# A change to a kernel

A Trainium2 kernel in raw Bass. Each change is traced through the code before it is run; then its result is given, and at the end why.

## The inputs

From the reference program:

~~~python
D_MODEL = 2048
BATCH = 1
SEQ = 256
DEPTH = 1
D_MIX = D_MODEL
D_CONV = D_MIX // 2
CONV_GROUPS = 16
CONV_WIDTH = 3
D_MLSTM = D_MIX - D_CONV
MLSTM_HEADS = 4
MLSTM_HEAD_DIM = D_MLSTM // MLSTM_HEADS
MLSTM_CHUNK = 64
N_KEYS = 128
N_EXPERTS = N_KEYS * N_KEYS
PEER_HEADS = 8
PEER_TOPK = 16
D_KEY = 256
PEER_BLOCK = 128
EPS = 1e-6
D_IN_PROJ = 3 * D_CONV + 4 * D_MLSTM + 2 * MLSTM_HEADS
kernel_name = "hymba_conv_mlstm_peer_layer"
_drawn_inputs = setup_inputs
def setup_inputs(seed: int = 0) -> dict:
    key = jax.random.key(seed)
    ks = jax.random.split(key, 16)
    f32 = jnp.float32
    nrm = lambda k, shape, s: jax.random.normal(k, shape, f32) * s
    x = jax.random.normal(ks[0], (BATCH, SEQ, D_MODEL), f32)
    norm_mix_g = 1.0 + nrm(ks[1], (DEPTH, D_MODEL), 0.02)
    w_in = nrm(ks[2], (DEPTH, D_MODEL, D_IN_PROJ), D_MODEL ** -0.5)
    b_igate = nrm(ks[3], (DEPTH, MLSTM_HEADS), 0.1)
    b_fgate = jnp.linspace(3.0, 6.0, MLSTM_HEADS, dtype=f32)[None, :] + nrm(ks[4], (DEPTH, MLSTM_HEADS), 0.1)
    conv_w = nrm(ks[5], (DEPTH, CONV_WIDTH, D_CONV), CONV_WIDTH ** -0.5)
    mlstm_norm_g = 1.0 + nrm(ks[6], (DEPTH, D_MLSTM), 0.02)
    w_out = nrm(ks[7], (DEPTH, D_MIX, D_MODEL), D_MIX ** -0.5)
    norm_ffn_g = 1.0 + nrm(ks[8], (DEPTH, D_MODEL), 0.02)
    w_query = nrm(ks[9], (DEPTH, D_MODEL, PEER_HEADS * D_KEY), D_MODEL ** -0.5)
    sub_keys_1 = nrm(ks[10], (DEPTH, N_KEYS, D_KEY // 2), (D_KEY // 2) ** -0.5)
    sub_keys_2 = nrm(ks[11], (DEPTH, N_KEYS, D_KEY // 2), (D_KEY // 2) ** -0.5)
    expert_u = nrm(ks[12], (DEPTH, N_EXPERTS, D_MODEL), D_MODEL ** -0.5)
    expert_v = nrm(ks[13], (DEPTH, N_EXPERTS, D_MODEL), PEER_HEADS ** -0.5)
    norm_final_g = 1.0 + nrm(ks[14], (D_MODEL,), 0.02)
    return {"x": x, "norm_mix_g": norm_mix_g, "w_in": w_in, "b_igate": b_igate,
            "b_fgate": b_fgate, "conv_w": conv_w, "mlstm_norm_g": mlstm_norm_g,
            "w_out": w_out, "norm_ffn_g": norm_ffn_g, "w_query": w_query,
            "sub_keys_1": sub_keys_1, "sub_keys_2": sub_keys_2, "expert_u": expert_u,
            "expert_v": expert_v, "norm_final_g": norm_final_g}
def setup_inputs(seed=0):
    import zlib
    import numpy as np
    out = dict(_drawn_inputs(seed))
    spreads = {}
    factors = {'b_igate': 200.0, 'mlstm_norm_g': 11.384, 'norm_final_g': 21.516, 'norm_ffn_g': 11.915}
    for name, (base, spread) in spreads.items():
        noise = np.random.default_rng([zlib.crc32(name.encode()), seed]).standard_normal(out[name].shape)
        drawn = base * np.exp(spread * noise) if base else spread * noise
        out[name] = __import__('jax').numpy.asarray(drawn.astype(out[name].dtype))
    for name, factor in factors.items():
        out[name] = (out[name] * factor).astype(out[name].dtype)
    return out
~~~

## The kernel

This version passes the check below. Parts that the changes do not touch are left out, as marked.

~~~python
from contextlib import ExitStack
import concourse.bass as bass
from concourse import mybir
ALU = mybir.AluOpType
ACT = mybir.ActivationFunctionType
AX_X = mybir.AxisListType.X
F32 = mybir.dt.float32
F32R = mybir.dt.float32r
BF16 = mybir.dt.bfloat16
U32 = mybir.dt.uint32
P = 128
EPS = 1e-6
LOWEST = -3.4028234663852886e38
def hybrid_layer(nc, x, norm_mix_g, w_in, b_igate, b_fgate, conv_w, mlstm_norm_g, w_out, norm_ffn_g,
                 w_query, sub_keys_1, sub_keys_2, expert_u, expert_v, norm_final_g, out):
    T, D = x.shape[1], x.shape[2]
    TT = T // P
    C = D // P
# ... lines 19 to 23 left out
    NE = expert_u.shape[1]
    TILES = NE // P
# ... lines 26 to 28 left out
    UW = 1024
    UC = UW // P
    GATES = 2 * NH
    assert (T, D, TILES, PICKS, NK, DK) == (256, 2048, 128, 128, 128, 128) and DC == DM == UW
    RAWS = 4
    GU = 2
# ... lines 35 to 40 left out
    PASSES = NIN + 4
    NPU = GU + C * PASSES
    NUU = 2 * TILES
    TB = T // 4
    PICK_TILES, GATE_TILES = 26, TB // 2
    REST0 = PICK_TILES + GATE_TILES
    REST = TILES - REST0
# ... lines 48 to 51 left out
    def slot_of(n):
        return n % RAWS
    def landed_at(n):
        return 16 * (n // RAWS + 1)
# ... lines 56 to 74 left out
    with ExitStack() as ctx:
        def sb(name, shape, dt=F32):
            return ctx.enter_context(nc.sbuf_tensor(name, shape, dt))
        def sem(name):
            return ctx.enter_context(nc.semaphore(name))
        x_kept = nc.dram_tensor("x_kept", (2, D, T), F32, kind="Internal").ap()
        x1_kept = nc.dram_tensor("x1_kept", (P, TT * D), F32, kind="Internal").ap()
        A = sb("A", [P, TILES * T])
# ... lines 83 to 87 left out
        raw = sb("raw", [P, RAWS, UW])
        xh3 = x_hi[:, :].rearrange("p (c t) -> p c t", t=T)
        xl3 = x_lo[:, :].rearrange("p (c t) -> p c t", t=T)
        v_hi = x_hi[:, :].rearrange("p (s n) -> p s n", n=UW)
        v_lo = x_lo[:, :].rearrange("p (s n) -> p s n", n=UW)
        a_hi = w_hi[:, :, 0:T]
        a_lo = w_lo[:, :, 0:T]
        ident = sb("ident", [P, P])
# ... lines 96 to 102 left out
        act_out = sb("act_out", [P, 2, T])
        COLS = 2 * C + UC + 3 * UC
        bias_i = sb("bias_i", [NH, 1])
        bias_f = sb("bias_f", [NH, 1])
        stat = sb("stat", [P, 64])
        ssq = sb("ssq", [P, 8])
# ... lines 109 to 118 left out
        x_res = work(TT * D).rearrange("p (a d) -> p a d", a=TT)
# ... lines 120 to 127 left out
        col_rows = work(P)[0:COLS, :]
        cols = work(COLS)
# ... lines 130 to 176 left out
        total = A[:, at:at + TT * PH]
        at += TT * PH
        rest = A[:, at:at + 2 * T].rearrange("p (s t) -> p s t", s=2)
        at += 2 * T
        assert at <= NIN * UC * T and PICK_TILES * T <= 8192
# ... lines 182 to 187 stand in the diff
        chunks16 = flat.rearrange("p (c t) -> p c t", t=T)
        natural = flat.rearrange("p (a d) -> p a d", a=TT)
# ... lines 190 to 196 stand in the diff
                                                         sem("root_done"), sem("rstd_done"))
# ... lines 198 to 203 stand in the diff
        gates_out, gate_step_pe, gate_step_act, gate_step_dve = (
            sem("gates_out"), sem("gate_step_pe"), sem("gate_step_act"), sem("gate_step_dve"))
        v_turned, v_ready, qk_done, expo_in, expo_out, sw_half, sw_ready, pv_done = (
            sem("v_turned"), sem("v_ready"), sem("qk_done"), sem("expo_in"), sem("expo_out"),
            sem("sw_half"), sem("sw_ready"), sem("pv_done"))
        den_ready, h_scaled, h_squared, h_rstd, h_ready, h_turned = (
            sem("den_ready"), sem("h_scaled"), sem("h_squared"), sem("h_rstd"), sem("h_ready"), sem("h_turned"))
        h_out, conv_step, mix_ready = sem("h_out"), sem("conv_step"), sem("mix_ready")
        mixo_turned, x1_ready, x1_stored = sem("mixo_turned"), sem("x1_ready"), sem("x1_stored")
        keys_turned, keysT_ready, s_done, s_copied = (sem("keys_turned"), sem("keysT_ready"),
                                                      sem("s_done"), sem("s_copied"))
        top_step, soft_in, soft_out, found_ready, found_turned, picks_ready = (
            sem("top_step"), sem("soft_in"), sem("soft_out"), sem("found_ready"), sem("found_turned"),
            sem("picks_ready"))
        hot_i_ready, hot_j_ready, hot_ready, parts_ready, gate_block, gate_applied = (
            sem("hot_i_ready"), sem("hot_j_ready"), sem("hot_ready"), sem("parts_ready"), sem("gate_block"),
            sem("gate_applied"))
        tile_landed = [sem(f"tile_landed{i}") for i in range(2)]
        dve_turned, ones_set, cand_used = sem("dve_turned"), sem("ones_set"), sem("cand_used")
        x_kept_sem, x_ordered = sem("x_kept_sem"), [sem(f"x_ordered{i}") for i in range(2)]
        u_turned, uh_split, ul_split, u_done, gelu_done, gated = (
# ... lines 225 to 232 stand in the diff
        MS, ROOT, INV, TMP = (stat[:, TT * i:TT * (i + 1)] for i in range(4))
        HN = TT * NH
        NQ, DEN, HSS, HMS, HROOT, HINV, HTMP = (stat[:, 8 + HN * i:8 + HN * (i + 1)] for i in range(7))
        NSQ = (2, 3, 2)
        SQ_PARTS = (((0, UW), (UW, 2 * UW)), ((0, UW), (UW, UW + 512), (UW + 512, 2 * UW)), ((0, UW), (UW, 2 * UW)))
        SQ0 = (0, NSQ[0] * TT, (NSQ[0] + NSQ[1]) * TT)
        sums = lambda r: ssq[:, 0:TT * NSQ[r]].rearrange("p (a n) -> p a n", a=TT)
        with nc.Block() as block:
            @block.sync
            def _(sp):
# ... lines 243 to 246 left out
                for n in range(GU):
                    sp.dma_start(raw[:, slot_of(n), :].rearrange("p (k m) -> p k m", m=P),
                                 gate_cols[:, n * UC:(n + 1) * UC, :]).then_inc(raw_landed[slot_of(n)], 16)
                for p in range(PASSES):
                    w = pass_weights(p)
                    def load(k, j):
                        sp.dma_start(raw[:, slot_of(unit0(p) + j), :], w[:, k, :])\
                            .then_inc(raw_landed[slot_of(unit0(p) + j)], 16)
                    for j in range(RAWS):
                        if unit0(p) + j >= RAWS:
                            sp.wait_ge(lo_split, unit0(p) + j - RAWS + 1)
                        load(j, j)
                    with sp.Fori(1, C // RAWS) as it:
                        for j in range(RAWS):
                            sp.wait_ge(lo_split, it * RAWS + (unit0(p) + j - RAWS + 1))
                            load(bass.ds(it * RAWS + j, 1), j)
                def load_tile(s, i):
                    sp.dma_start(raw_tile[:, s, :], u_rows[:, i, :]).then_inc(tile_landed[s], 16)
# ... lines 265 to 268 left out
                for i in range(2):
                    sp.wait_ge(lo_split, NPU - 2 + 2 * i)
                    load_tile(tile_slot(i), i)
                with sp.Fori(1, REST0 // 2) as it:
                    for i in range(2):
                        sp.wait_ge(u_turned, it * 4 + (2 * i - 2))
                        load_tile(tile_slot(i), bass.ds(it * 2 + i, 1))
# ... lines 276 to 282 stand in the diff
                    for n, xx in enumerate((xh3, xl3)):
                        for b in range(B4):
                            sp.dma_start(xx[b * Q32:(b + 1) * Q32, cs, :].bitcast(F32),
                                         x_kept[n].rearrange("(b c q) t -> b q c t", b=B4, q=Q32)[b, :, cs, :])\
                                .then_inc(x_ordered[half], 16)
                with sp.Fori(1, REST // 2) as it:
                    for i in range(2):
                        sp.wait_ge(dve_turned, it * 4 + (2 * i - 2))
# ... lines 291 to 295 left out
                for n in range(RAWS):
                    sp.wait_ge(dve_turned, 2 * REST - (2 if n < 2 else 0))
                    sp.dma_start(raw[:, slot_of(NPU + n), :], v_rows[:, n // 2, (n % 2) * UW:(n % 2 + 1) * UW])\
                        .then_inc(raw_landed[slot_of(NPU + n)], 16)
                with sp.Fori(1, NUU // RAWS) as it:
                    for j in range(RAWS):
                        sp.wait_ge(vl_split, it * RAWS + (j - RAWS + 1))
# ... lines 303 to 311 stand in the diff
            @block.gpsimd
            def _(pool):
                def first_part(b, tokens, made, free):
                    pool.wait_ge(hot_j_ready, made)
                    if free is not None:
                        pool.wait_ge(gate_block, free)
                    nc.gpsimd.tensor_tensor(hot[:, b, 1, :, :], hot_j[:, :, :],
                                            picks[:, 2, tokens].unsqueeze(2).broadcast_to([P, 4, P]), ALU.mult)                        .then_inc(hot_ready, 1)
                def gelu_to_A(i, b, ready):
                    pool.wait_ge(gelu_done, ready)
                    nc.gpsimd.tensor_tensor(A3[:, i, :], act_out[:, b, :], A3[:, i, :], ALU.mult).then_inc(gated, 1)
                pool.memset(ident[:, :], 0.0).then_inc(constants, 1)
# ... lines 324 to 332 left out
                    pool.affine_select(out=causal[:, c0:c0 + P], in_=causal[:, c0:c0 + P], compare_op=ALU.is_ge,
                                       fill=0.0, base=0, pattern=[[1, P]], channel_multiplier=-1)\
                        .then_inc(masks, 1)
# ... lines 336 to 346 stand in the diff
                pool.wait_ge(cand_used, 1)
                pool.memset(cand, 1.0).then_inc(ones_set, 1)
                pool.wait_ge(picks_ready, 1)
                first_part(0, slice(0, 4), 1, None)
                for a, b in ((8192, NIN * UC * T), (NIN * UC * T + 2 * TT * D + TT * PH * 256, WORK_END)):
                    pool.memset(A[:, a:b], 1.0).then_inc(ones_set, 1)
                for g in range(1, 4):
                    first_part(g % 2, slice(4 * g, 4 * g + 4), g + 1, g - 1 if g >= 2 else None)
                with pool.Fori(1, TB // 4) as it:
                    for j in range(4):
                        first_part(j % 2, bass.ds(it * 16 + 4 * j, 4), it * 4 + (j + 1), it * 4 + (j - 1))
                pool.wait_ge(gate_applied, TB)
                with pool.Fori(0, REST // 2) as it:
                    gelu_to_A(bass.ds(it * 2 + (REST0 - 1), 1), 1, it * 2 + REST0)
# ... lines 361 to 375 stand in the diff
                        elif c == UC:
                            pe.wait_ge(scaled, 3 * round_no + TT + 1)
                            pe.wait_ge(scaled_act, round_no + 1)
                        elif c == C - 2 and round_no == NORM_MIX:
                            pe.wait_ge(cols_ready, 1)
# ... lines 381 to 385 left out
                def project(p, k0=0, k1=C):
                    acc = flat[:, half_of(p) * 2048:(half_of(p) + 1) * 2048]
                    def unit(u_wait, k, j, first):
# ... lines 389 to 414 left out
                for n in range(GU):
                    pe.wait_ge(lo_split, n + 1)
                    pe.wait_ge(lo_taken, (UC + 2, C)[n])
# ... lines 418 to 428 left out
                def turn_v(a):
                    for c in range(UC):
                        last = nc.tensor.transpose(flat[:, UW + c * P:UW + (c + 1) * P],
                                                   proj["v"][:, c, a * P:(a + 1) * P], ident[:, :])
                    last.then_inc(v_turned, 1)
                pe.wait_ge(pass_out, CX)
                for a in range(TT):
# ... lines 436 to 441 stand in the diff
                for g in range(2):
                    for a in range(TT):
                        last = nc.tensor.transpose(ps[0:NH, 1, g * T + a * P:g * T + (a + 1) * P],
                                                   gate_nat[:, a, g * NH:(g + 1) * NH], ident[:, :])
                last.then_inc(gate_step_pe, 1)
# ... lines 447 to 452 stand in the diff
                pe.wait_ge(pass_out, CC)
                pe.wait_ge(gate_step_dve, 11)
                pe.wait_ge(masks, 5)
                for h in HEADS:
                    last = nc.tensor.matmul(ps[:, 4 + h // 2, (h % 2) * T:(h % 2 + 1) * T], select[0:NH, h, :],
# ... lines 458 to 537 left out
                pe.wait_ge(keys_landed, 32)
# ... lines 539 to 553 left out
                def turn_unit(j, landed, free):
# ... lines 555 to 557 left out
                    if free is not None:
                        pe.wait_ge(ul_split, free)
                    o = (j % 2) * UW
                    for c in range(UC):
# ... lines 562 to 574 stand in the diff
                    last.then_inc(u_done, 1)
                def turn_and_score(j, it, u0):
                    turn_unit(j, it * 16 + tile_landed_at(u0 // 2 + j // 2), it * 4 + (u0 + j - 1))
                    score_unit((j - 1) % 4, it * 4 + (u0 + j),
# ... lines 579 to 601 left out
                def gate_tokens(b, made, applied):
# ... lines 603 to 605 left out
                    if applied is not None:
                        pe.wait_ge(gate_applied, applied)
# ... lines 608 to 613 left out
                def gate_body(it, first):
                    for j in range(4):
                        turn_and_score(j, it, 2 * PICK_TILES)
                        if not (first and j == 0):
                            if first and j == 1:
                                pe.wait_ge(picks_ready, 1)
                            gate_tokens((j - 1) % 2, it * 4 + j, None if first and j < 3 else it * 4 + (j - 2))
# ... lines 621 to 644 stand in the diff
                                last = nc.tensor.matmul(
                                    ps[:, a * 4 + half * 2 + q, :], aa[:, s, a * P:(a + 1) * P],
                                    vv[:, v, q * 512:(q + 1) * 512], start=first and n == 0, stop=False,
# ... lines 648 to 653 stand in the diff
                        sum_unit(j, it * RAWS + (j + 1), it * 2 + (j // 2 + 1), False)
            @block.scalar
            def _(act):
                row = 0
# ... lines 658 to 664 stand in the diff
                def squares(src, junk, r, a, n):
# ... lines 666 to 671 stand in the diff
                def scale_last(r):
                    act.wait_ge(inv_ready, r + 1)
                    nc.scalar.activation(xs[:, TT - 1, UW:2 * UW], x_res[:, TT - 1, UW:2 * UW], ACT.Copy,
                                         scale=INV[:, TT - 1:TT]).then_inc(scaled_act, 1)
                def take_hi(gain, round_no):
                    for c in range(C):
                        if c % 2 == 0:
                            act.wait_ge(turned, C // 2 * round_no + c // 2 + 1)
                        nc.scalar.activation(xh3[:, c, :], chunks16[:, c, :], ACT.Copy, scale=gain[:, c:c + 1])\
                            .then_inc(hi_taken, 1)
                def hi_unit(u_landed, j, free, n0):
                    act.wait_ge(raw_landed[slot_of(n0 + j)], u_landed)
                    if free is not None:
                        act.wait_ge(unit_done, free)
                    nc.scalar.activation(w_hi[:, (n0 + j) % 2, :], raw[:, slot_of(n0 + j), :], ACT.Copy)\
                        .then_inc(hi_split, 1)
                def evacuate_half(p, q, dst, scale=1.0, func=ACT.Copy, done=None):
                    act.wait_ge(unit_done, unit0(p) + C)
# ... lines 690 to 699 left out
                def pass_hi_first(p):
                    for j in range(RAWS):
                        n = unit0(p) + j
                        hi_unit(landed_at(n), j, n - 1 if n >= 2 else None, unit0(p))
                def pass_hi_rest(p):
                    with act.Fori(1, C // RAWS) as it:
# ... lines 706 to 718 stand in the diff
                    hi_unit(landed_at(n), n, None, 0)
                take_hi(g_mix, NORM_MIX)
                for p in range(CX):
                    pass_hi_first(p)
                    if p == 0:
                        act.wait_ge(unit_done, GU)
                        nc.scalar.activation(gate_acc, ps[:, 4, 0:T], ACT.Copy).then_inc(gates_out, 1)
# ... lines 726 to 732 left out
                def v_natural(a):
                    act.wait_ge(v_turned, a + 1)
                    nc.scalar.activation(v_nat[:, a, :, 0:DH], flat[:, UW:2 * UW].rearrange("p (h v) -> p h v", v=DH),
                                         ACT.Copy).then_inc(v_ready, 1)
                def exponential(h):
                    act.wait_ge(expo_in, h + 1)
                    nc.scalar.activation(sw[:, h, :], sw[:, h, :], ACT.Exp, scale=-1.0).then_inc(expo_out, 1)
                def scale_h(jt):
                    act.wait_ge(den_ready, jt + 1)
                    for h in HEADS:
                        g = jt * NH + h
                        nc.scalar.activation(h_nat[:, jt, h, :], ps[:, h, 0:DH], ACT.Copy,
                                             scale=DEN[:, g:g + 1]).then_inc(h_scaled, 1)
# ... lines 746 to 752 left out
                def mixed_hi(m):
                    act.wait_ge(mix_ready, m // 2 + 1 if m < MIX // 2 else m - MIX // 4 + 1)
                    act.wait_ge(unit_done, unit0(O) + (UC if m < MIX // 2 else C))
                    nc.scalar.activation(xh3[:, 2 * m:2 * m + 2, :], mixT[:, 2 * m:2 * m + 2, :], ACT.Copy)\
                        .then_inc(hi_taken, 1)
                hi_to(CX, 0, 5)
                evacuate_half(CX - 1, 0, proj["v"])
                hi_to(CX, 5, 6)
                evacuate_half(CX - 1, 1, proj["v"])
                hi_to(CX, 6, 8)
# ... lines 763 to 768 stand in the diff
                hi_to(CX, 10, 11)
                act.wait_ge(gate_step_dve, 3)
                nc.scalar.activation(rows[0:NH, 5, :], rows[0:NH, 4, :], ACT.Exp, scale=-1.0)\
# ... lines 772 to 835 left out
                for a in range(TT):
                    act.wait_ge(x1_ready, a + 1)
                    squares(x_res, xs, NORM_FFN, a, 0)
                    hi_to(NIN + 1, 10 + a, 11 + a)
                for s, k in enumerate((sub_keys_1, sub_keys_2)):
                    act.dma_start(keys[:, s, :], k[0]).then_inc(keys_landed, 16)
                hi_to(NIN + 1, 12, 16)
# ... lines 843 to 854 stand in the diff
                hi_to(NIN + 3, 0, 5)
                evacuate_half(NIN + 2, 0, qT)
                hi_to(NIN + 3, 5, 6)
# ... lines 858 to 862 left out
                def copy_scores(half, a):
                    act.wait_ge(s_done, half * TT + a + 1)
                    o = half * 2048 + a * UW
                    g0 = a * 2 * PH + half * PH
                    nc.scalar.activation(scores[:, g0:g0 + PH, :], flat[:, o:o + UW].rearrange("p (g n) -> p g n", n=NK),
                                         ACT.Copy).then_inc(s_copied, 1)
# ... lines 869 to 873 left out
                def u_hi(j, turned_at, free):
                    act.wait_ge(u_turned, turned_at)
                    if free is not None:
# ... lines 877 to 887 stand in the diff
                u_hi(1, 2, None)
                copy_scores(1, 1)
                u_hi(2, 3, 1)
                gelu_into(A3[:, 0, :], 0, 2)
# ... lines 892 to 903 left out
                def hot_parts(b, token, ready, free):
                    act.wait_ge(hot_j_ready, ready)
                    if free is not None:
                        act.wait_ge(gate_block, free)
                    for t in range(4):
                        for part in range(2):
                            last = nc.scalar.activation(hot[:, b, 2 + part, t, :], hot_j[:, t, :], ACT.Copy,
                                                        scale=parts[:, part, token(t)])
# ... lines 912 to 927 left out
                def hi_of_turned(j, ready, free):
                    act.wait_ge(dve_turned, ready)
                    act.wait_ge(u_done, free)
                    nc.scalar.activation(
# ... lines 932 to 946 stand in the diff
                    nc.scalar.activation(a_hi[:, s, :], A3[:, i, :], ACT.Copy).then_inc(ah_ready, 1)
                def v_hi_of(j, landed, free):
# ... lines 949 to 970 stand in the diff
                def chain(ins):
                    newtons[0] += 1
                    ins.then_inc(newton, 1)
# ... lines 974 to 987 stand in the diff
                    nc.vector.engine_nop().then_inc(inv_ready, 1)
                def scale_x():
                    for a, h in ((0, 0), (1, 0), (0, 1)):
                        nc.vector.tensor_scalar(xs[:, a, h * UW:(h + 1) * UW], x_res[:, a, h * UW:(h + 1) * UW],
                                                INV[:, a:a + 1], None, ALU.mult).then_inc(scaled, 1)
                def take_lo(gain, hi_before, c0=0, c1=C):
                    for c in range(c0, c1):
                        if c % 2 == 0:
                            dve.wait_ge(hi_taken, hi_before + c + 2)
                        nc.vector.scalar_tensor_tensor(out=xl3[:, c, :], in0=chunks16[:, c, :],
                                                       scalar=gain[:, c:c + 1], in1=xh3[:, c, :].bitcast(F32),
                                                       op0=ALU.mult, op1=ALU.subtract).then_inc(lo_taken, 1)
                def lo_unit(ready, j, n0):
                    dve.wait_ge(hi_split, ready)
# ... lines 1002 to 1004 left out
                def pass_lo(p):
                    for j in range(RAWS):
                        lo_unit(unit0(p) + j + 1, j, unit0(p))
# ... lines 1008 to 1013 stand in the diff
                for n in range(GU):
                    lo_unit(n + 1, n, 0)
                dve.wait_ge(cols_ready, 1)
# ... lines 1017 to 1033 left out
                def mask(h):
                    dve.wait_ge(expo_out, h + 1)
                    nc.vector.tensor_tensor(sw[:, h, :], sw[:, h, :], causal, ALU.mult).then_inc(sw_half, 1)
# ... lines 1037 to 1083 left out
                def output_gate(m):
                    nc.vector.tensor_tensor(mixT[:, 2 * m:2 * m + 2, :], mixT[:, 2 * m:2 * m + 2, :],
                                            proj["o"][:, 2 * m - UC:2 * m - UC + 2, :], ALU.mult).then_inc(mix_ready, 1)
                def mixed_lo(m):
                    dve.wait_ge(hi_taken, C + m + 1)
# ... lines 1089 to 1095 stand in the diff
                gate_chain(nc.vector.scalar_tensor_tensor(out=R(4), in0=R(1), scalar=-1.0, in1=R(1),
                                                          op0=ALU.mult, op1=ALU.max))
                lo_to(CX, 10, 12)
                dve.wait_ge(gate_step_act, 2)
                gate_chain(nc.vector.tensor_scalar(R(6), R(5), 1.0, None, ALU.add))
# ... lines 1101 to 1130 left out
                weights(1)
                lo_to(CC, 13, 14)
                weights(2)
# ... lines 1134 to 1139 stand in the diff
                denominators(0)
                lo_to(CB, 8, 9)
                conv(None, 4, 8)
# ... lines 1143 to 1156 left out
                nc.vector.tensor_scalar(HMS, HSS, 1.0 / DH, EPS, ALU.mult, ALU.add).then_inc(h_rstd, 1)
# ... lines 1158 to 1382 left out
                def turn_unit(j, landed, free):
# ... lines 1384 to 1389 left out
                    half = UW // B4
                    u = raw_tile[:, s, :].rearrange("p (e f) -> p e f", e=B4)
                    nc.vector.transpose(turned_u[:, j % 2, :].rearrange("p (e f) -> p e f", e=B4),
                                        u[:, :, (j % 2) * half:(j % 2 + 1) * half]).then_inc(dve_turned, 1)
                def lo_of_turned(j, ready):
                    dve.wait_ge(uh_split, ready)
# ... lines 1396 to 1400 left out
                dve.wait_ge(gate_block, TB - 1)
# ... lines 1402 to 1409 left out
                for j in range(4):
                    n = NUU - 4 + j
                    if j < 3:
                        turn_unit(j + 1, tile_landed_at(TILES - 2 + (j + 1) // 2), n)
                    lo_of_turned(j, n + 1)
                def a_lo_of(i, s, ready):
                    dve.wait_ge(ah_ready, ready)
                    nc.vector.tensor_tensor(a_lo[:, s, :], A3[:, i, :], a_hi[:, s, :].bitcast(F32), ALU.subtract)\
# ... lines 1418 to 1425 stand in the diff
                        a_lo_of(n // 2, n // 2, n // 2 + 1)
                    v_lo_of(n, n + 1)
                with dve.Fori(1, NUU // RAWS) as it:
                    for j in range(RAWS):
# ... lines 1430 to 1449 stand in the diff
    import numpy as _np
    import concourse.bacc as _bacc
    from concourse import mybir as _mybir
# ... lines 1453 to 1463 left out
~~~

## The check

Each version is built for the chip and then run in the instruction-level simulator with its race detector on. The run must end, and the outputs must be finite and agree with the reference within bounds. A version can fail by a data race, a semaphore race, a deadlock, NaN or inf, wrong values, a read of memory that it has not written, or a refusal by the build. The simulator fills memory that was never written with NaN and refuses most reads of bytes that still belong to an earlier tile. The race detector takes semaphore waits and drains, with what follows from them, as order. Queue order serves between TensorE's matmuls and transposes, except in the row-tile case below; on another engine it does not order a compute instruction's write after an earlier compute instruction's read, whatever the distance. It also counts as data races, when nothing orders them, two engines on one PSUM bank and 32-partition quadrant, reads included; two matmuls from different row tiles of one tiling mode into one bank and quadrant; and two Pool instructions in which different Q7 cores both read or both write the same 16 partitions, the cores being counted from each operand's start partition. A wait on an engine's compute instruction covers its earlier compute instructions. Most reads of SBUF or PSUM bytes last written under another tensor's name are refused, padding included.

## Change 1, to the kernel above

~~~diff
--- before.py
+++ after.py
@@ -182,6 +182,7 @@
         x1_back = A[:, 0:TT * D].rearrange("p (a d) -> p a d", a=TT)
         g_final = A[:, TT * D:TT * D + D]
         y_out = A[:, TT * D + D:2 * TT * D + D].rearrange("p (a d) -> p a d", a=TT)
+        spare = A[:, 2 * TT * D + D:3 * TT * D + D].rearrange("p (a d) -> p a d", a=TT)
         FREED = (2 * TT * D + D) // T + 2
         ps = ctx.enter_context(nc.psum_tensor("ps", [P, 8, 512], F32))
         flat = ps[:, :, :].rearrange("p b n -> p (b n)")
@@ -190,7 +191,8 @@
         back = flat[:, 2048:4096].rearrange("p (a d) -> p a d", a=TT)
         raw_landed = [sem(f"raw_landed{i}") for i in range(RAWS)]
         x_landed = [sem(f"x_landed{i}") for i in range(2 * TT)]
-        small_landed, keys_landed = sem("small_landed"), sem("keys_landed")
+        mix_gain_landed, small_landed, keys_landed = (sem("mix_gain_landed"), sem("small_landed"),
+                                                      sem("keys_landed"))
         cols_turned, cols_ready = sem("cols_turned"), sem("cols_ready")
         constants, masks = sem("constants"), sem("masks")
         squares_done, mean_done, root_done, rstd_done = (sem("squares_done"), sem("mean_done"),
@@ -198,6 +200,7 @@
         newton, scaled, scaled_act, inv_ready, turned, hi_taken, lo_taken = (
             sem("newton"), sem("scaled"), sem("scaled_act"), sem("inv_ready"), sem("turned"), sem("hi_taken"),
             sem("lo_taken"))
+        warm = sem("warm")
         half_out_act, half_out_dve = sem("half_out_act"), sem("half_out_dve")
         hi_split, lo_split, unit_done, pass_out = (sem("hi_split"), sem("lo_split"), sem("unit_done"),
                                                    sem("pass_out"))
@@ -225,8 +228,8 @@
             sem("u_turned"), sem("uh_split"), sem("ul_split"), sem("u_done"), sem("gelu_done"), sem("gated"))
         ah_ready, al_ready, vh_split, vl_split, v_done = (
             sem("ah_ready"), sem("al_ready"), sem("vh_split"), sem("vl_split"), sem("v_done"))
-        tail_landed, x2_ready, out_ready, out_stored = (
-            sem("tail_landed"), sem("x2_ready"), sem("out_ready"), sem("out_stored"))
+        tail_landed, x2_ready, out_stored = sem("tail_landed"), sem("x2_ready"), sem("out_stored")
+        out_ready = [sem(f"out_ready{a}") for a in range(TT)]
         HEADS = range(NH)
         QK_BANK = (6, 7, 4, 5)
         NORM_MIX, NORM_FFN, NORM_FINAL = range(3)
@@ -276,7 +279,7 @@
                 for i in range(2):
                     sp.wait_ge(u_turned, 2 * REST0 + 2 * i - 2)
                     load_quads(tile_slot(i), REST0 + i)
-                sp.wait_ge(x_kept_sem, 32)
+                sp.wait_ge(x_kept_sem, 16 * 8)
                 for half in range(2):
                     sp.wait_ge(u_done, 2 * REST0 - 1 + half)
                     cs = slice(half * UC, (half + 1) * UC)
@@ -303,9 +306,9 @@
                         sp.dma_start(raw[:, slot_of(NPU + j), :],
                                      v_rows[:, bass.ds(it * 2 + j // 2, 1), (j % 2) * UW:(j % 2 + 1) * UW])\
                             .then_inc(raw_landed[slot_of(NPU + j)], 16)
-                for a in range(TT):
-                    for h in range(2):
-                        sp.wait_ge(out_ready, 2 * a + h + 1)
+                for h in range(2):
+                    for a in range(TT):
+                        sp.wait_ge(out_ready[a], h + 1)
                         sp.dma_start(out2[:, a, h * UW:(h + 1) * UW], y_out[:, a, h * UW:(h + 1) * UW])\
                             .then_inc(out_stored, 16)
                 sp.wait_ge(out_stored, 16 * TT * 2)
@@ -336,11 +339,16 @@
                 pool.affine_select(out=select, in_=select, compare_op=ALU.not_equal, fill=1.0, base=0,
                                    pattern=[[-1, NH], [0, P]], channel_multiplier=1).then_inc(masks, 1)
                 pool.wait_ge(x1_ready, 3 * TT)
-                pool.dma_start(x1_kept, x_res.rearrange("p a d -> p (a d)")).then_inc(x1_stored, 16)
+                for n in range(4):
+                    cs = slice(n * UW, (n + 1) * UW)
+                    pool.dma_start(x1_kept[:, cs], x_res.rearrange("p a d -> p (a d)")[:, cs]).then_inc(x1_stored, 16)
+                    pool.wait_ge(x1_stored, 16 * (n + 1))
                 pool.wait_ge(lo_taken, C + MIX + C)
-                for n, xx in enumerate((xh3, xl3)):
-                    pool.dma_start(x_kept[n].rearrange("(c p) t -> p c t", p=P), xx.bitcast(F32))                        .then_inc(x_kept_sem, 16)
-                pool.wait_ge(x1_stored, 16)
+                for n in range(8):
+                    cs = slice(n % 4 * 4, n % 4 * 4 + 4)
+                    pool.dma_start(x_kept[n // 4].rearrange("(c p) t -> p c t", p=P)[:, cs, :],
+                                   (xh3, xl3)[n // 4][:, cs, :].bitcast(F32)).then_inc(x_kept_sem, 16)
+                    pool.wait_ge(x_kept_sem, 16 * (n + 1))
                 pool.wait_ge(s_copied, 2 * TT)
                 for a, b in ((PICK_TILES * T, 8192), (NIN * UC * T, NIN * UC * T + 2 * TT * D), (WORK_END, TILES * T)):
                     pool.memset(A[:, a:b], 1.0).then_inc(ones_set, 1)
@@ -361,15 +369,19 @@
                     gelu_to_A(bass.ds(it * 2 + REST0, 1), 0, it * 2 + (REST0 + 1))
                 gelu_to_A(TILES - 1, 1, TILES)
                 pool.wait_ge(al_ready, FREED)
-                pool.dma_start(x1_back.rearrange("p a d -> p (a d)"), x1_kept).then_inc(tail_landed, 16)
+                for n in range(4):
+                    cs = slice(n * UW, (n + 1) * UW)
+                    pool.dma_start(x1_back.rearrange("p a d -> p (a d)")[:, cs], x1_kept[:, cs])\
+                        .then_inc(tail_landed, 16)
+                    pool.wait_ge(tail_landed, 16 * (n + 1))
                 pool.dma_start(g_final, norm_final_g.rearrange("(o d) -> o d", o=1).broadcast_to([P, D]))\
                     .then_inc(tail_landed, 16)
             @block.tensor
             def _(pe):
                 def turn_x(round_no):
                     if round_no == NORM_MIX:
-                        pe.wait_ge(small_landed, 16 * 8)
-                        nc.tensor.transpose(ps[:, 7, 0:COLS], col_rows, ident[0:COLS, 0:COLS]).then_inc(cols_turned, 1)
+                        pe.wait_ge(mix_gain_landed, 16)
+                        nc.tensor.transpose(ps[:, 7, 0:C], col_rows[0:C, :], ident[0:C, 0:C]).then_inc(cols_turned, 1)
                     for c in range(C):
                         if c == 0:
                             pe.wait_ge(scaled, 3 * round_no + TT)
@@ -436,6 +448,8 @@
                     last = nc.tensor.transpose(ps[:, 0, a * P:(a + 1) * P], gate_acc[:, a * P:(a + 1) * P],
                                                ident[:, :])
                 last.then_inc(gate_step_pe, 1)
+                pe.wait_ge(small_landed, 16 * 7)
+                nc.tensor.transpose(ps[:, 0, T:T + COLS], col_rows, ident[0:COLS, 0:COLS]).then_inc(cols_turned, 1)
                 turn_v(0)
                 project(CX, 6, 8)
                 pe.wait_ge(gate_step_act, 1)
@@ -447,6 +461,7 @@
                 pe.wait_ge(v_ready, 2)
                 turn_v(1)
                 project(CX, 8, 16)
+                pe.wait_ge(cols_ready, 2)
                 pe.wait_ge(v_ready, TT + 1)
                 pe.wait_ge(gate_step_dve, 2)
                 project(CC, 0, 6)
@@ -562,13 +577,13 @@
                         last = nc.tensor.transpose(flat[:, o + c * P:o + (c + 1) * P],
                                                    raw_tile[:, s, o + c * P:o + (c + 1) * P], ident[:, :])
                     last.then_inc(u_turned, 1)
-                def score_unit(j, ready, free):
+                def score_unit(j, ready, free, bank0=4):
                     pe.wait_ge(ul_split, ready)
                     if free is not None:
                         pe.wait_ge(gelu_done, free)
                     for c in range(UC):
                         for n, (w, xx) in enumerate(((w_hi, xh3), (w_hi, xl3), (w_lo, xh3))):
-                            last = nc.tensor.matmul(ps[:, 4 + j // 2, 0:T], w[:, j % 2, c * P:(c + 1) * P],
+                            last = nc.tensor.matmul(ps[:, bank0 + j // 2, 0:T], w[:, j % 2, c * P:(c + 1) * P],
                                                     xx[:, (j % 2) * UC + c, :],
                                                     start=j % 2 == 0 and c == 0 and n == 0,
                                                     stop=j % 2 == 1 and c == UC - 1 and n == 2)
@@ -621,24 +636,23 @@
                 gate_body(0, True)
                 with pe.Fori(1, TB // 4) as it:
                     gate_body(it, False)
+                score_unit(3, 2 * REST0, None)
                 gate_tokens(1, TB, TB - 2)
-                score_unit(3, 2 * REST0, None)
-                def rest_body(it):
-                    for j in range(4):
-                        score_unit(j, it * 4 + (2 * REST0 + j + 1),
-                                   it * 2 + (REST0 + j // 2 - 1) if j % 2 == 0 else None)
                 for j in range(4):
                     if j < 2:
                         pe.wait_ge(x_ordered[j], 16 * 2 * B4)
-                    score_unit(j, 2 * REST0 + j + 1, REST0 + j // 2 - 1 if j % 2 == 0 else None)
+                    if j % 2 == 0:
+                        pe.wait_ge(gate_applied, TB - 1 + j // 2)
+                    score_unit(j, 2 * REST0 + j + 1, None, 6)
                 with pe.Fori(1, REST // 2) as it:
-                    rest_body(it)
-                pe.wait_ge(gelu_done, TILES)
+                    for j in range(4):
+                        score_unit(j, it * 4 + (2 * REST0 + j + 1),
+                                   it * 2 + (REST0 + j // 2 - 1) if j % 2 == 0 else None, 6)
                 def sum_unit(j, v_ok, a_ok, first):
                     pe.wait_ge(vl_split, v_ok)
                     if j % 2 == 0:
                         pe.wait_ge(al_ready, a_ok)
-                    half, s, v = j % 2, j // 2, (NPU + j) % RAWS
+                    half, s, v = j % 2, j // 2, j
                     for a in range(TT):
                         for n, (aa, vv) in enumerate(((a_hi, v_hi), (a_hi, v_lo), (a_lo, v_hi))):
                             for q in range(UW // 512):
@@ -648,6 +662,8 @@
                                     skip_group_check=True)
                     last.then_inc(v_done, 1)
                 for n in range(RAWS):
+                    if n == 1:
+                        pe.wait_ge(gelu_done, TILES)
                     sum_unit(n, n + 1, n // 2 + 1, n < 2)
                 with pe.Fori(1, NUU // RAWS) as it:
                     for j in range(RAWS):
@@ -658,7 +674,7 @@
                 for v in (norm_mix_g[0], norm_ffn_g[0], mlstm_norm_g[0], conv_w[0, 0], conv_w[0, 1], conv_w[0, 2]):
                     n = v.shape[0] // P
                     act.dma_start(col_rows[row:row + n, :], v.rearrange("(c p) -> c p", p=P))\
-                        .then_inc(small_landed, 16)
+                        .then_inc(small_landed if row else mix_gain_landed, 16)
                     row += n
                 act.dma_start(bias_i[:, :], b_igate.rearrange("o h -> h o")).then_inc(small_landed, 16)
                 act.dma_start(bias_f[:, :], b_fgate.rearrange("o h -> h o")).then_inc(small_landed, 16)
@@ -666,6 +682,11 @@
                     c0, c1 = SQ_PARTS[r][n]
                     nc.scalar.activation(junk[:, a, c0:c1], src[:, a, c0:c1], ACT.Square,
                                          accum_out=sums(r)[:, a, n:n + 1]).then_inc(squares_done, 1)
+                warmed = [0]
+                def warm_root():
+                    act.wait_ge(warm, warmed[0] + 1)
+                    nc.scalar.activation(stat[:, 63:64], stat[:, 63:64], ACT.Sqrt).then_inc(warm, 1)
+                    warmed[0] += 1
                 def root(r):
                     act.wait_ge(mean_done, r + 1)
                     nc.scalar.activation(ROOT, MS, ACT.Sqrt).then_inc(root_done, 1)
@@ -706,13 +727,14 @@
                         for j in range(RAWS):
                             n = unit0(p) + j
                             hi_unit(it * 16 + landed_at(n), j, it * RAWS + (n - 1), unit0(p))
-                act.wait_ge(cols_turned, 1)
-                nc.scalar.activation(cols[:, :], ps[:, 7, 0:COLS], ACT.Copy).then_inc(cols_ready, 1)
+                warm_root()
                 for n in range(NSQ[NORM_MIX]):
                     for a in range(TT):
                         act.wait_ge(x_landed[n * TT + a], 16)
                         squares(x_res, xs, NORM_MIX, a, n)
                 root(NORM_MIX)
+                act.wait_ge(cols_turned, 1)
+                nc.scalar.activation(cols[:, 0:C], ps[:, 7, 0:C], ACT.Copy).then_inc(cols_ready, 1)
                 scale_last(NORM_MIX)
                 act.wait_ge(cols_ready, 1)
                 for n in range(GU):
@@ -763,6 +785,8 @@
                 act.wait_ge(gate_step_pe, 1)
                 nc.scalar.activation(gate_nat, ps[:, 0, 0:T].rearrange("p (a m) -> p a m", a=TT)[:, :, P - GATES:P],
                                      ACT.Copy).then_inc(gate_step_act, 1)
+                act.wait_ge(cols_turned, 2)
+                nc.scalar.activation(cols[:, C:COLS], ps[:, 0, T + C:T + COLS], ACT.Copy).then_inc(cols_ready, 1)
                 v_natural(0)
                 hi_to(CX, 8, 10)
                 v_natural(1)
@@ -843,12 +867,14 @@
                 hi_to(NIN + 2, 0, 1)
                 evacuate_half(NIN + 1, 0, mixoT[:, UC:2 * UC, :], done=half_out_act)
                 hi_to(NIN + 2, 1, 2)
+                warm_root()
                 for n in range(1, NSQ[NORM_FFN]):
                     for a in range(TT):
                         act.wait_ge(x1_ready, n * TT + a + 1)
                         squares(x_res, xs, NORM_FFN, a, n)
                 root(NORM_FFN)
                 scale_last(NORM_FFN)
+                act.wait_ge(cols_ready, 2)
                 take_hi(g_ffn, NORM_FFN)
                 hi_to(NIN + 2, 2, 4)
                 pass_hi_rest(NIN + 2)
@@ -877,11 +903,11 @@
                         act.wait_ge(u_done, free)
                     nc.scalar.activation(w_hi[:, j % 2, :], flat[:, (j % 2) * UW:(j % 2 + 1) * UW], ACT.Copy)\
                         .then_inc(uh_split, 1)
-                def gelu_into(dst, b, done_at, free=None):
+                def gelu_into(dst, b, done_at, free=None, bank0=4):
                     act.wait_ge(u_done, done_at)
                     if free is not None:
                         act.wait_ge(gated, free)
-                    nc.scalar.activation(dst, ps[:, 4 + b, 0:T], ACT.Gelu).then_inc(gelu_done, 1)
+                    nc.scalar.activation(dst, ps[:, bank0 + b, 0:T], ACT.Gelu).then_inc(gelu_done, 1)
                 act.wait_ge(unit_done, NPU)
                 u_hi(0, 1, None)
                 copy_scores(1, 0)
@@ -932,15 +958,17 @@
                         w_hi[:, j % 2, :].rearrange("p (c e q) -> p c e q", e=B4, q=Q32),
                         turned_u[:, j % 2, :].rearrange("p (e c q) -> p c e q", e=B4, q=Q32), ACT.Copy)\
                         .then_inc(uh_split, 1)
-                with act.Fori(0, REST // 2) as it:
+                def rest_body(it, first):
                     for j in range(4):
                         n = 2 * REST0 + j
                         hi_of_turned(j, it * 4 + (j + 1), it * 4 + (n - 1))
                         if j % 2 == 1:
                             b = (j // 2 - 1) % 2
-                            gelu_into(act_out[:, b, :], b, it * 4 + (n - 1), it * 2 + (GATE_TILES + j // 2 - 2))
-                gelu_into(act_out[:, 1, :], 1, NUU, TILES - 2 - PICK_TILES)
-                act.wait_ge(gated, TILES - PICK_TILES)
+                            gelu_into(act_out[:, b, :], b, it * 4 + (n - 1), it * 2 + (GATE_TILES + j // 2 - 2),
+                                      4 if first and j == 1 else 6)
+                rest_body(0, True)
+                with act.Fori(1, REST // 2) as it:
+                    rest_body(it, False)
                 def a_hi_of(i, s, free):
                     if free is not None:
                         act.wait_ge(v_done, free)
@@ -949,22 +977,34 @@
                     act.wait_ge(raw_landed[slot_of(NPU + j)], landed)
                     if free is not None:
                         act.wait_ge(v_done, free)
-                    nc.scalar.activation(v_hi[:, (NPU + j) % RAWS, :], raw[:, slot_of(NPU + j), :], ACT.Copy)\
+                    nc.scalar.activation(v_hi[:, j, :], raw[:, slot_of(NPU + j), :], ACT.Copy)\
                         .then_inc(vh_split, 1)
-                for n in range(RAWS):
-                    if n % 2 == 0:
-                        a_hi_of(n // 2, n // 2, None)
+                act.wait_ge(gate_applied, TB)
+                act.wait_ge(u_done, NUU - 1)
+                a_hi_of(0, 0, None)
+                for n in range(2):
                     v_hi_of(n, landed_at(NPU + n), None)
+                gelu_into(act_out[:, 1, :], 1, NUU, TILES - 2 - PICK_TILES, 6)
+                a_hi_of(1, 1, None)
+                for n in range(2, RAWS):
+                    v_hi_of(n, landed_at(NPU + n), None)
+                act.wait_ge(gated, TILES - PICK_TILES)
                 with act.Fori(1, NUU // RAWS) as it:
                     for j in range(RAWS):
                         if j % 2 == 0:
                             a_hi_of(bass.ds(it * 2 + j // 2, 1), j // 2, it * RAWS + (j - 2))
                         v_hi_of(j, it * 16 + landed_at(NPU + j), it * RAWS + (j - 3))
+                warm_root()
                 for n in range(NSQ[NORM_FINAL]):
                     for a in range(TT):
                         act.wait_ge(x2_ready, n * TT + a + 1)
-                        squares(x1_back, y_out, NORM_FINAL, a, n)
+                        squares(x1_back, spare, NORM_FINAL, a, n)
                 root(NORM_FINAL)
+                act.wait_ge(inv_ready, NORM_FINAL + 1)
+                for h in range(2):
+                    cs = slice(h * UW, (h + 1) * UW)
+                    nc.scalar.activation(y_out[:, 1, cs], y_out[:, 1, cs], ACT.Copy, scale=INV[:, 1:2])\
+                        .then_inc(out_ready[1], 1)
             @block.vector
             def _(dve):
                 newtons = [0]
@@ -974,14 +1014,17 @@
                     dve.wait_ge(newton, newtons[0])
                 def inverse_root(ms, root, inv, tmp):
                     chain(nc.vector.reciprocal(inv, root))
-                    chain(nc.vector.tensor_tensor(tmp, inv, inv, ALU.mult))
+                    chain(nc.vector.scalar_tensor_tensor(out=tmp, in0=inv, scalar=-0.5, in1=inv, op0=ALU.mult,
+                                                         op1=ALU.mult))
                     chain(nc.vector.tensor_tensor(tmp, tmp, ms, ALU.mult))
-                    chain(nc.vector.tensor_scalar(tmp, tmp, -0.5, 1.5, ALU.mult, ALU.add))
-                    chain(nc.vector.tensor_tensor(inv, inv, tmp, ALU.mult))
-                def rstd(r):
+                    chain(nc.vector.scalar_tensor_tensor(out=inv, in0=tmp, scalar=1.5, in1=inv, op0=ALU.add,
+                                                         op1=ALU.mult))
+                def rstd(r, meanwhile=None):
                     dve.wait_ge(squares_done, SQ0[r] + TT * NSQ[r])
                     chain(nc.vector.tensor_reduce(TMP, sums(r), AX_X, ALU.add))
                     nc.vector.tensor_scalar(MS, TMP, 1.0 / D, EPS, ALU.mult, ALU.add).then_inc(mean_done, 1)
+                    if meanwhile is not None:
+                        meanwhile()
                     dve.wait_ge(mean_done, r + 1)
                     dve.wait_ge(root_done, r + 1)
                     inverse_root(MS, ROOT, INV, TMP)
@@ -1008,6 +1051,7 @@
                     with dve.Fori(1, C // RAWS) as it:
                         for j in range(RAWS):
                             lo_unit(it * RAWS + (unit0(p) + j + 1), j, unit0(p))
+                nc.vector.memset(stat[:, 63:64], 1.0).then_inc(warm, 1)
                 nc.vector.memset(v_nat[:, :, :, DH:DH + 1], 1.0).then_inc(v_ready, 1)
                 rstd(NORM_MIX)
                 scale_x()
@@ -1089,7 +1133,7 @@
                     nc.vector.tensor_tensor(xl3[:, 2 * m:2 * m + 2, :], mixT[:, 2 * m:2 * m + 2, :],
                                             xh3[:, 2 * m:2 * m + 2, :].bitcast(F32), ALU.subtract).then_inc(lo_taken, 1)
                 lo_to(CX, 0, 10)
-                dve.wait_ge(small_landed, 16 * 8)
+                dve.wait_ge(small_landed, 16 * 7)
                 dve.wait_ge(gate_step_pe, 2)
                 gate_chain(nc.vector.tensor_scalar(R(0), ps[0:NH, 1, 0:T], bias_i[:, 0:1], None, ALU.add))
                 gate_chain(nc.vector.tensor_scalar(R(1), ps[0:NH, 1, T:2 * T], bias_f[:, 0:1], None, ALU.add))
@@ -1134,6 +1178,7 @@
                 weights(3)
                 lo_to(CC, 14, 16)
                 lo_to(CB, 0, 7)
+                dve.wait_ge(cols_ready, 2)
                 dve.wait_ge(pass_out, CB)
                 conv(None, 0, 4)
                 lo_to(CB, 7, 8)
@@ -1418,8 +1463,7 @@
                         .then_inc(al_ready, 1)
                 def v_lo_of(j, ready):
                     dve.wait_ge(vh_split, ready)
-                    s = (NPU + j) % RAWS
-                    nc.vector.tensor_tensor(v_lo[:, s, :], raw[:, slot_of(NPU + j), :], v_hi[:, s, :].bitcast(F32),
+                    nc.vector.tensor_tensor(v_lo[:, j, :], raw[:, slot_of(NPU + j), :], v_hi[:, j, :].bitcast(F32),
                                             ALU.subtract).then_inc(vl_split, 1)
                 for n in range(RAWS):
                     if n % 2 == 0:
@@ -1430,20 +1474,24 @@
                         if j % 2 == 0:
                             a_lo_of(bass.ds(it * 2 + j // 2, 1), j // 2, it * 2 + (j // 2 + 1))
                         v_lo_of(j, it * RAWS + (j + 1))
-                dve.wait_ge(tail_landed, 32)
+                def x2_times_gain(a, cs, ready):
+                    dve.wait_ge(x2_ready, ready)
+                    nc.vector.tensor_tensor(y_out[:, a, cs], x1_back[:, a, cs], g_final[:, cs], ALU.mult)\
+                        .then_inc(scaled, 1)
+                dve.wait_ge(tail_landed, 16 * 5)
                 for h in range(2):
                     cs = slice(h * UW, (h + 1) * UW)
                     dve.wait_ge(v_done, NUU - 1 + h)
                     for a in range(TT):
                         nc.vector.tensor_tensor(x1_back[:, a, cs], natural[:, a, cs], x1_back[:, a, cs], ALU.add)\
                             .then_inc(x2_ready, 1)
-                rstd(NORM_FINAL)
-                for a in range(TT):
-                    for h in range(2):
-                        cs = slice(h * UW, (h + 1) * UW)
-                        nc.vector.scalar_tensor_tensor(out=y_out[:, a, cs], in0=x1_back[:, a, cs],
-                                                       scalar=INV[:, a:a + 1], in1=g_final[:, cs],
-                                                       op0=ALU.mult, op1=ALU.mult).then_inc(out_ready, 1)
+                    for a in range(TT - h):
+                        x2_times_gain(a, cs, h * TT + a + 1)
+                rstd(NORM_FINAL, lambda: x2_times_gain(1, slice(UW, 2 * UW), 2 * TT))
+                for h in range(2):
+                    cs = slice(h * UW, (h + 1) * UW)
+                    nc.vector.tensor_scalar(y_out[:, 0, cs], y_out[:, 0, cs], INV[:, 0:1], None, ALU.mult)\
+                        .then_inc(out_ready[0], 1)
 _INS = ["x", "norm_mix_g", "w_in", "b_igate", "b_fgate", "conv_w", "mlstm_norm_g", "w_out", "norm_ffn_g",
         "w_query", "sub_keys_1", "sub_keys_2", "expert_u", "expert_v", "norm_final_g"]
 def kernel(**inputs):
~~~

### Trace

1. The hunks, in order.
   - `spare` is a view of A, columns 10240 to 14336.
   - `mix_gain_landed`, `warm` and per-`a` `out_ready` are new semaphores.
   - The sync queue waits `x_kept_sem` at 128, and the output stores loop h outside a.
   - Pool splits the `x1_kept`, `x_kept` and `x1_back` DMAs into pieces, each with its own wait.
   - TensorE first turns only the 16 gain rows into bank 7. The full 64-row turn moves after the gate turn, into bank 0 columns T to T+64, followed by a `cols_ready` wait at 2.
   - `score_unit` and `gelu_into` gain `bank0`, and the remaining tiles use banks 6 and 7.
   - `sum_unit` takes `v = j`, and the `gelu_done` wait moves to n == 1.
   - ScalarE gains `warm_root` on `stat[:, 63:64]`, copies `cols` in two parts, reorders the first `a_hi_of`/`v_hi_of`, and scales half of the output.
   - VectorE changes `inverse_root`, `rstd`, the memset of column 63 and the tail.

2. Sizes and small counts. TT·D = 4096, so `y_out` is 6144 to 10240 and `spare` is 10240 to 14336, inside 32768. FREED = 10240/256 + 2 = 42. `small_landed` now gets five gain or conv rows plus two biases, 7·16 = 112, matching both `16 * 7` waits. The first row group has `row == 0` and goes to `mix_gain_landed`, 16. Both are consistent.

3. Pool DMAs. `x1_stored` climbs 16, 32, 48, 64 with a wait after each piece. `x_kept_sem` reaches 128 after eight, and sync waits for 128. `tail_landed` reaches 64 by waited steps, then `g_final` makes 80, and VectorE waits `16 * 5`. Each wait needs every increment issued so far, so none can pass on a partial mix.

4. First turn. `col_rows[0:C, :]` goes to `ps[:, 7, 0:C]` after `mix_gain_landed` 16. ScalarE copies after `cols_turned` 1. `take_hi(g_mix)` follows a `cols_ready` 1 wait, and TensorE waits `cols_ready` 1 at c == C−2 before its later bank-7 transposes. The order of turn, copy, `take_hi` and later bank-7 transposes is the old one, with fewer columns.

5. Second turn, into bank 0. TensorE runs, in order: two transposes of `gate_acc` into `ps[:, 0, a * P:(a + 1) * P]`; `last.then_inc(gate_step_pe, 1)`; `pe.wait_ge(small_landed, 16 * 7)`; then a transpose into `ps[:, 0, T:T + COLS]`. COLS = 32 + 8 + 24 = 64, so the output is 128 partitions by columns 256 to 320 of bank 0.
   ScalarE runs `act.wait_ge(gate_step_pe, 1)`, then reads `ps[:, 0, 0:T]` on all 128 partitions into `gate_nat` with `.then_inc(gate_step_act, 1)`, and only afterwards `act.wait_ge(cols_turned, 2)`.
   Question: does something order the ScalarE read against the new TensorE write?

6. From TensorE's side, `pe.wait_ge(gate_step_act, 1)` stands after `turn_v(0)` and `project(CX, 6, 8)`, so after the new transpose. The only wait between the `gate_step_pe` increment and the transpose is `small_landed`, raised by DMAs issued at the start of ScalarE's block. It says nothing of the read. From ScalarE's side, the read follows `gate_step_pe` 1, which comes from the instruction before the new transpose, and `cols_turned` 2 is waited for after the read. No path leads either way.

7. Do disjoint columns save it? Columns 0 to 255 and 256 to 319 share the 2 KiB bank 0, in all four quadrants. The Trainium skill, PSUM page, states that a TensorE write and a ScalarE read in one bank and quadrant collide even at disjoint columns. Such pairs are counted by the check. With DMAs landed long before, the transpose even follows directly on the increment that starts the read. The pair stays unordered whatever the timing.

8. The second `cols` copy reads bank 0 after `cols_turned` 2. TensorE then waits `cols_ready` 2 before `project(CC, ...)`, and VectorE before `conv`. This later part is ordered; the fault lies only with the `gate_nat` read.

9. Scratch of `warm_root`. HN = 2·4 = 8, and the seventh name, HTMP, is `stat[:, 56:64]`, so column 63 is HTMP's last column. `warm` goes 1 by memset, then 2, 3, 4 by ScalarE, each wait exact. The first root sees 1.0. The second precedes NORM_FFN. If omitted head-normalisation lines call `inverse_root` with HTMP, the new form leaves tmp = −0.5·inv²·ms, about −0.5, where the old form left about 1. A Sqrt of that would give NaN in scratch. The call itself is left out, so this remains a second, later suspicion. That NaN would not be read by the output path.

10. `inverse_root` values: inv·(1.5 − 0.5·inv²·ms) is the same Newton step. Operands are SBUF and the chain waits between instructions.

11. Remaining tiles. The last gate-period `score_unit(3, 2 * REST0, None)` writes bank 5, and `rest_body(0, True)` reads 4 + 1 = 5 at j == 1. At j == 3, b = 0 reads bank 6. For a middle trip, tile REST0+2·it in bank 6 waits `gelu_done` at REST0+2·it−1, the count including its predecessor. Bank 7 is likewise shifted by one. The first use of 6 and 7 waits `gate_applied` TB−1 and TB. The lines defining the gate banks are left out.

12. Sum start. Unit 0 writes banks 0, 1, 4, 5 and unit 1 writes 2, 3, 6, 7, after `gelu_done` TILES. The early `a_hi_of(0, 0, None)` and `v_hi_of(0..1)` follow `u_done` NUU−1. The last u unit uses w slot 1 and chunks 8 to 15, while v slots 0 and 1 cover chunks 0 to 7. `v = j` is used alike by ScalarE, VectorE and TensorE.

13. Tail. `x2_times_gain` orders itself on `x2_ready`, and `rstd`'s `meanwhile` issues the fourth product before the `root_done` wait. ScalarE's scaling waits `inv_ready` 3, which follows all four. The stores wait `out_ready[a]` at h+1.

14. Ranking: the bank-0 pair of step 5 comes in the CX pass, before the second warm root, and no schedule orders it. The forecast is a data race: the moved transpose of `col_rows` against the `gate_nat` read, a PSUM bank conflict. The possible NaN of step 9 would only be met later.

Verdict before the run: it fails with a data race (chance of passing: 4 in 100).

### Result

The version failed with a data race.

~~~text
PsumBankConflict: PSUM bank conflict (core 0): Activation READ(ps) and the earlier PE WRITE(ps) both use PSUM bank 0, partitions 0-31, and nothing orders them: the earlier instruction is PE instruction #1380 and engine Activation is only synchronized with PE instructions through #1379.
Prior Instruction I-2054 :  PE Matmult wait:S[small_landed]>=112 out=[dt.float32@ps_set+256:[[4096, 128], [1, 64]]] in=[dt.float32@ident_set:[[128, 64], [1, 64]], dt.float32@A_set+30872:[[32768, 64], [1, 128]]] start_tensor_calc=True stop_tensor_calc=True is_transpose=True tile_size=(64, 128) tile_position=(0, 0)  update:S[cols_turned]++1
Current Instruction I-5812 : ACT Activation wait:S[gate_step_pe]>=1 out=[dt.float32@A_set+30856:[[32768, 128], [1, 16]]] in=[dt.float32@ps_set+120:[[4096, 128], [128, 2], [1, 8]], 0, 1, 0] func=ActivationFunctionType.Copy  update:S[gate_step_act]++1
~~~

## Trying a fix

Steps 5 to 7 found this: PE #1380 is the `col_rows` transpose at `ps+256`, and I-5812 is the `gate_nat` read, synchronized only through #1379. A repair can put `gate_step_act` 1 before that write; moving it behind the existing wait reuses a proven wait position.

~~~diff
--- before.py
+++ after.py
@@ -449,9 +449,9 @@
                                                ident[:, :])
                 last.then_inc(gate_step_pe, 1)
-                pe.wait_ge(small_landed, 16 * 7)
-                nc.tensor.transpose(ps[:, 0, T:T + COLS], col_rows, ident[0:COLS, 0:COLS]).then_inc(cols_turned, 1)
                 turn_v(0)
                 project(CX, 6, 8)
                 pe.wait_ge(gate_step_act, 1)
+                pe.wait_ge(small_landed, 16 * 7)
+                nc.tensor.transpose(ps[:, 0, T:T + COLS], col_rows, ident[0:COLS, 0:COLS]).then_inc(cols_turned, 1)
                 for g in range(2):
                     for a in range(TT):
~~~

The bank 0 write now waits for the read's completion. A new circular wait is the risk: ScalarE stops at `cols_turned` 2 before `v_natural(0)` and `hi_to(CX, 8, 10)`, but units 6 and 7 are split before that, and turn 1 of v comes later. The increments of `cols_turned` keep their order. What may still be hidden is the second `warm_root` taking a negative value from column 63, or a gate-bank conflict in left-out lines; neither looks decisive. Chance of passing: 80 in 100.

The patched version stopped with an error in the simulator.

~~~text
AssertionError: Valid range for Sqrt on the Scalar Engine is [0.0, 3.32306998946229e35], got -0.49999914
~~~

### A second try, on top of the first

The bank conflict is gone, and the fault suspected in step 9 now shows. The message gives a Sqrt input of -0.49999914. `warm_root` takes the Sqrt of `stat[:, 63:64]`, but with HN = 8 the slice `stat[:, 56:64]` is HTMP. The new `inverse_root` leaves tmp = -0.5·inv²·ms, about -0.5, where the old one left about 1; likely a left-out head-normalisation line calls it on HTMP. The memset of 1.0 is thus overwritten before the second `warm_root`. The repair can give the warming value a column of its own. `stat` is full: columns 0 to 7 and 8 to 63 are named. `ssq` has 8 columns and `sums` reaches at most TT·3 = 6, so column 7 is free in the printed lines.

~~~diff
--- before.py
+++ after.py
@@ -686,5 +686,5 @@
                 def warm_root():
                     act.wait_ge(warm, warmed[0] + 1)
-                    nc.scalar.activation(stat[:, 63:64], stat[:, 63:64], ACT.Sqrt).then_inc(warm, 1)
+                    nc.scalar.activation(ssq[:, 7:8], ssq[:, 7:8], ACT.Sqrt).then_inc(warm, 1)
                     warmed[0] += 1
                 def root(r):
@@ -1052,5 +1052,5 @@
                         for j in range(RAWS):
                             lo_unit(it * RAWS + (unit0(p) + j + 1), j, unit0(p))
-                nc.vector.memset(stat[:, 63:64], 1.0).then_inc(warm, 1)
+                nc.vector.memset(ssq[:, 7:8], 1.0).then_inc(warm, 1)
                 nc.vector.memset(v_nat[:, :, :, DH:DH + 1], 1.0).then_inc(v_ready, 1)
                 rstd(NORM_MIX)
~~~

Column 7 of `ssq` holds 1.0 from the memset, and each Sqrt writes 1.0 back, so all three `warm_root` calls stay in range; `warm` still orders them. The square sums use columns 0 to 5 only. The risk is a left-out use of column 7, or a later fault that the stop concealed: the tile banks 6 and 7, the early `a_hi_of`, or the tail. Their printed waits looked consistent. Chance of passing: 85 in 100.

The patched version passed the check.

The check passes, and both faults are cured: the move orders the bank 0 write after the read, and the warming value has its own column, as far as the printed lines show. The first edit was run alone and stopped at the Sqrt; the second was not run alone, and the patched version was not run on a chip. The second turn now comes after `turn_v(0)` and `project(CX, 6, 8)`, so ScalarE's wait for it, which stands where it stood, can end only after them. The first try's "neither looks decisive" proved false: the `warm_root` input stopped the next run. That a left-out line calls `inverse_root` on HTMP stays a guess, which the value near -0.5 and the pass support.

## Why change 1 failed

The deciding rule is the check's, and the Trainium skill's PSUM page states it as well: two engines conflict by bank and 32-partition quadrant, not by address. The kernel before the change had no such transpose here; its one turn of `col_rows` went to bank 7 at the start. On a chip, overlap of the two accesses raises `PSUM_COLLISION` and can return wrong read data, by the same page; how often they overlap is not run.

The second fault has its own rule: a scratch value that is read again needs bytes that nothing else writes in between, and the simulator refuses a Sqrt whose input is below 0.0. Before the change there was no `warm_root`, so nothing printed took a root of HTMP, and the old `inverse_root`, if called on it, would have left it near 1.

The trace in hindsight. Steps 5 to 7 decided the first run.

Step 5's "reads `ps[:, 0, 0:T]` on all 128 partitions" is too wide in its columns: the slice `P - GATES:P` with GATES = 8 takes 16 columns, 120 to 127 and 248 to 255. The conflict by bank stands.

Step 9 counted column 63 rightly and foresaw the value near -0.5, and the run after the first patch bore that out. It took the outcome for a NaN in scratch that the output path would not read. The simulator instead stops at the Sqrt itself, so the second fault was a failure in its own right.

Step 11 left the gate banks open, their lines being left out. The patched version keeps banks 6 and 7 and passed, so the check found no conflict there.

To carry over. When a TensorE write is inserted between a semaphore increment and the other engine's PSUM read released by it, check by bank and quadrant, disjoint columns included, that the reader waits for the new write or the write waits for the read. When a change adds a scratch value, check whether a named slice covers its column, and if one does, that nothing writes through it while the value is still needed.
